# Two-layer trunk: convolution, attention, retention and gated feed-forward branches

A Trainium2 kernel in Tile, and a series of changes to it. Each change is traced through the code, then its result is given.

`trunk` runs two layers; `Stream` brings each layer's packed weights (`wpack`) from DRAM in units of eight 128-column blocks, and ScalarE and GpSimd split every unit into a `hi` and a `lo` tile. `slot` takes one unit, prepares later ones with `ahead()`, runs postponed work, and calls `gemm`, which accumulates three TensorE passes per block of a unit into a `psA` tile that VectorE evicts. Attention, retention, convolution and the normalisations `gn_side` and `ln_side` are generators in `side` and `extra`; `tick()` advances them in the middle of each `gemm` and, outside the `w_ffn_down` loop, before it. Tile slots (12 of `qpool`, 16 of tag `w`, 3 of `raw`, 2 each of `hi` and `lo`) are granted at first write and freed after the last access. The traces take each engine to follow the written order, as `tc.manual_schedule()` asks, so a wait is harmless when what it waits for does not, directly or through other waits, stand behind the waiting instruction.

## The inputs

The reference program's inputs, by name, type and shape:

~~~text
x_prompt: float32 [1, 512, 1024]
x_sample: float32 [1, 32, 1024]
state_conv: float32 [2, 1, 30, 512]
state_ret: float32 [2, 1, 8, 64, 64]
cache_fox_k: float32 [2, 1, 256, 8, 64]
cache_fox_v: float32 [2, 1, 256, 8, 64]
cache_fox_logf: float32 [2, 1, 256, 8]
state_ffn_conv: float32 [2, 1, 2, 2816]
g_mix: float32 [2, 1024]
w_in: float32 [2, 1024, 7688]
b_fgate: float32 [2, 8]
w_dw_conv: float32 [2, 31, 512]
b_dw_conv: float32 [2, 512]
ln_conv_g: float32 [2, 512]
ln_conv_b: float32 [2, 512]
w_conv_out: float32 [2, 512, 1024]
gn_ret_g: float32 [2, 512]
w_ret_out: float32 [2, 512, 1024]
g_q_fox: float32 [2, 64]
g_k_fox: float32 [2, 64]
w_fox_out: float32 [2, 512, 1024]
w_out: float32 [2, 1024, 1024]
g_ffn: float32 [2, 1024]
w_ffn_up: float32 [2, 1024, 5632]
w_ffn_dw: float32 [2, 3, 2816]
b_ffn_dw: float32 [2, 2816]
w_ffn_down: float32 [2, 2816, 1024]
~~~

## The kernel

This version passes the check below.

~~~python
import math
from collections import deque
from contextlib import ExitStack
import numpy as np
import concourse.bass as bass
import concourse.tile as tile
from concourse import mybir
from concourse._compat import with_exitstack
F32 = mybir.dt.float32
F32R = mybir.dt.float32r
AF = mybir.ActivationFunctionType
ALU = mybir.AluOpType
AX = mybir.AxisListType
P = 128
DEPTH = 2
D = 1024
NS = 32
NP = 512
T = NS + NP
HN = T // 2
PAST = 256
EPS = 1e-6
SQH = math.sqrt(0.5)
BIG = 1.0e30
UW = 1024
NFF = 22
HFF = 11
NB = 7
CU = 30 + NS + 30 + NP
CO = CU - 30
C_COS, C_SIN = 0, T
C_M2 = 2 * T
C_DQ = C_M2 + 8 * P
C_KD = C_DQ + 4 * P
C_SD = C_KD + 16
C_ID = C_SD + 8
C_TRI = C_ID + P
C_BLK = C_TRI + P
C_MSK = C_BLK + P
C_SMK = C_MSK + P
C_ALL = C_SMK + NS
P_GM = 0
P_DW = P_GM + 8
P_DB = P_DW + 4 * 31
P_LG = P_DB + 4
P_LB = P_LG + 4
P_GN = P_LB + 4
P_GQ = P_GN + 4
P_GK = P_GQ + 1
P_GF = P_GK + 1
P_FW = P_GF + 8
P_FB = P_FW + NFF * 3
P_BF = P_FB + NFF
P_ALL = P_BF + 8
BRANCH = [("g", 0), ("g", 1), ("g", 2), ("g", 3), ("y", 0), ("g", 4), ("g", 5), ("y", 2), ("g", 6), ("g", 7), ("y", 4), ("y", 6)]
BRANCH_STEPS = [BRANCH, BRANCH, BRANCH[:4] + [("r", i) for i in range(4)] + BRANCH[4:]]
def layer_units():
    units = []
    def full(name, col):
        units.append([(name, k, col) for k in range(8)])
    def w_in(col, n):
        for j in range(n):
            full("w_in", col + j * P)
    def branch(gate, name):
        def y(m):
            units.append([(name, k, mm * P) for mm in (m, m + 1) for k in range(4)])
        for kind, i in BRANCH_STEPS[gate]:
            if kind == "y":
                y(i)
            elif kind == "r":
                full("w_in", 2560 + i * P)
            else:
                full("w_in", 4616 + gate * D + i * P)
    w_in(512, 4)
    w_in(0, 4)
    w_in(3072, 12)
    w_in(1024, 12)
    branch(2, "w_fox_out")
    branch(0, "w_conv_out")
    branch(1, "w_ret_out")
    for m in range(8):
        full("w_out", m * P)
    for half in range(2):
        for j in range(half * HFF, (half + 1) * HFF):
            full("w_ffn_up", j * P)
            full("w_ffn_up", (NFF + j) * P)
        blocks = [("w_ffn_down", half * HFF + k, m * P) for m in range(8) for k in range(HFF)]
        units.extend(blocks[i : i + 8] for i in range(0, len(blocks), 8))
    return units
UNITS = layer_units()
NU = len(UNITS)
@with_exitstack
def trunk(ctx, tc, x_in, wpack, wff, consts, params, s_conv, s_ret, s_cache, s_clf, s_ffn,
          y_out, o_conv, o_ret, o_fk, o_fv, o_lf, o_ffn):
    nc = tc.nc
    PS = bass.MemoryType.PSUM
    mm = nc.tensor.matmul
    act = nc.scalar.activation
    vtt = nc.vector.tensor_tensor
    stt = nc.vector.scalar_tensor_tensor
    gtt = nc.gpsimd.tensor_tensor
    dma = nc.sync.dma_start
    cpool = ctx.enter_context(tc.tile_pool(name="cpool", bufs=1))
    qpool = ctx.enter_context(tc.tile_pool(name="qpool", bufs=12))
    wpool = ctx.enter_context(tc.tile_pool(name="wpool", bufs=16))
    spool = ctx.enter_context(tc.tile_pool(name="spool", bufs=2))
    upool = ctx.enter_context(tc.tile_pool(name="upool", bufs=2))
    dpool = ctx.enter_context(tc.tile_pool(name="dpool", bufs=2, space=bass.MemoryType.DRAM))
    psA = ctx.enter_context(tc.tile_pool(name="psA", bufs=2, space=PS))
    psS = ctx.enter_context(tc.tile_pool(name="psS", bufs=2, space=PS))
    psT = ctx.enter_context(tc.tile_pool(name="psT", bufs=1, space=PS))
    psO = ctx.enter_context(tc.tile_pool(name="psO", bufs=1, space=PS))
    def Q(dt=F32):
        return qpool.tile([P, 4, T], dt, tag="q", name="q")
    def Wt(n=T):
        t = wpool.tile([P, 608], F32, tag="w", name="w")
        return t[:, :n]
    def half(ap, h):
        return ap[:, h * HN : (h + 1) * HN]
    def two(ap):
        return ap.rearrange("p (h n) -> p h n", h=2)
    def psS_t():
        return psS.tile([P, 512], F32, tag="s", name="s")
    def psT_t():
        return psT.tile([P, 512], F32, tag="t", name="t")
    def psO_t():
        return psO.tile([P, 512], F32, tag="o", name="o")
    cst = cpool.tile([P, C_ALL], F32, name="cst")
    ident = cst[:, C_ID : C_ID + P]
    tri = cst[:, C_TRI : C_TRI + P]
    blk = cst[:, C_BLK : C_BLK + P]
    cosT = cst[:, C_COS : C_COS + T]
    sinT = cst[:, C_SIN : C_SIN + T]
    m2 = cst[:, C_M2 : C_M2 + 8 * P].rearrange("p (h n) -> p h n", h=8)
    dq = cst[:, C_DQ : C_DQ + 4 * P].rearrange("p (h n) -> p h n", h=4)
    kdp = cst[:, C_KD : C_KD + 8]
    kds = cst[:, C_KD + 8 : C_KD + 16]
    sdp = cst[:, C_SD : C_SD + 4]
    sds = cst[:, C_SD + 4 : C_SD + 8]
    cmask = cst[:, C_MSK : C_MSK + P]
    smask = cst[:, C_SMK : C_SMK + NS]
    o1024 = cpool.tile([P, P], F32, name="o1024")
    o512 = cpool.tile([P, P], F32, name="o512")
    ones = cpool.tile([P, P], F32, name="ones")
    epst = cpool.tile([P, 1], F32, name="epst")
    nc.vector.memset(o1024, 1.0 / 1024)
    nc.vector.memset(o512, 1.0 / 512)
    nc.vector.memset(ones, 1.0)
    nc.vector.memset(epst, EPS)
    class Stream:
        def __init__(self):
            self.at = 0
            self.raw = {}
            self.hl = {}
            self.nd = 0
            self.ns = 0
        def load(self, upto):
            while self.nd <= min(upto, DEPTH * NU - 1):
                r = upool.tile([P, UW], F32, tag="raw", name="raw", bufs=3)
                dma(r, wpack[self.nd])
                self.raw[self.nd] = r
                self.nd += 1
        def split(self, upto):
            while self.ns <= min(upto, DEPTH * NU - 1):
                self.load(self.ns)
                r = self.raw.pop(self.ns)
                hi = upool.tile([P, UW], F32R, tag="hi", name="hi")
                lo = upool.tile([P, UW], F32R, tag="lo", name="lo")
                act(hi, r, AF.Copy)
                gtt(lo, r, hi.bitcast(F32), op=ALU.subtract)
                self.hl[self.ns] = (hi, lo)
                self.ns += 1
        def take(self):
            u = self.at
            self.at += 1
            self.split(u)
            self.hl.pop(u - 1, None)
            hi, lo = self.hl[u]
            return [(hi[:, i * P : (i + 1) * P], lo[:, i * P : (i + 1) * P]) for i in range(8)]
        def ahead(self):
            self.load(self.at + 1)
            self.split(self.at)
    ws = Stream()
    side = deque()
    extra = deque()
    extra_n = [2]
    def step(q):
        while q:
            try:
                next(q[0])
                return
            except StopIteration:
                q.popleft()
    def tick():
        step(side)
        for _ in range(extra_n[0]):
            step(extra)
    def drain(q):
        while q:
            step(q)
    later = []
    def after(fn, lag=1):
        later.append([lag, fn])
    def run_later():
        now = [e for e in later if e[0] <= 1]
        keep = [e for e in later if e[0] > 1]
        later.clear()
        for e in keep:
            e[0] -= 1
        later.extend(keep)
        for e in now:
            e[1]()
    def flush_later():
        while later:
            run_later()
    def gemm(blocks, rhs):
        acc = psA.tile([P, 2, 512], F32, tag="acc", name="acc")
        n = len(blocks)
        for i, (b, (xh, xl)) in enumerate(zip(blocks, rhs)):
            if isinstance(b, tuple):
                passes = ((b[0], xh), (b[0], xl), (b[1], xh))
            else:
                passes = ((b, xh), (b, xl))
            for h in range(2):
                for j, (w, x) in enumerate(passes):
                    mm(acc[:, h, :HN], w, half(x, h), start=(i == 0 and j == 0),
                       stop=(i == n - 1 and j == len(passes) - 1))
            if i == n // 2 - 1:
                tick()
        return acc[:, :, :HN]
    def slot(rhs, done):
        blocks = ws.take()
        ws.ahead()
        run_later()
        tick()
        done(gemm(blocks, rhs))
    def hl_split(hi, lo, src, scale=None):
        if scale is None:
            act(hi, src, AF.Copy)
            vtt(lo, src, hi.bitcast(F32), op=ALU.subtract)
        else:
            act(hi, src, AF.Copy, scale=scale)
            stt(lo, src, scale, hi.bitcast(F32), op0=ALU.mult, op1=ALU.subtract)
    def rsqrt(out, v):
        n = v.shape[-1]
        y0 = Wt(n)
        act(y0, v, AF.Abs_reciprocal_sqrt, bias=epst)
        y2 = Wt(n)
        act(y2, y0, AF.Square, scale=SQH)
        stt(y2, v, EPS, y2, op0=ALU.add, op1=ALU.mult)
        stt(out, y2, 1.5, y0, op0=ALU.subtract, op1=ALU.mult, reverse0=True)
    class Norm:
        def __init__(self, g):
            self.g = g
            self.hi = [Q(F32R) for _ in range(2)]
            self.lo = [Q(F32R) for _ in range(2)]
            self.ss = spool.tile([P, T], F32, tag="ss", name="ss", bufs=1)
            self.R = None
        def feed(self, k, x):
            hi, lo = self.rhs()[k]
            hl_split(hi, lo, x, self.g[:, k : k + 1])
            if k == 0:
                act(self.ss, x, AF.Square)
            else:
                sq = Wt()
                act(sq, x, AF.Square)
                gtt(self.ss, self.ss, sq, op=ALU.add)
        def finish(self):
            self.R = spool.tile([P, T], F32, tag="R", name="R", bufs=1)
            for h in range(2):
                p = psS_t()[:, :HN]
                mm(p, o1024, half(self.ss, h), start=True, stop=True)
                rsqrt(half(self.R, h), p)
        def rhs(self):
            return [(self.hi[k // 4][:, k % 4, :], self.lo[k // 4][:, k % 4, :]) for k in range(8)]
        def evict(self, out, acc, scale=None):
            if scale is None:
                vtt(two(out), acc, two(self.R), op=ALU.mult)
            else:
                stt(two(out), acc, scale, two(self.R), op0=ALU.mult, op1=ALU.mult)
    x_src = x_in
    par = spool.tile([P, P_ALL], F32, tag="par", name="par")
    dma(par, params[0])
    ws.load(0)
    norm = Norm(par[:, P_GM : P_GM + 8])
    for k in range(8):
        xk = Wt()
        dma(xk, x_in[:, k, :])
        if k == 1:
            dma(cst, consts)
        if k == 3:
            ws.load(1)
        norm.feed(k, xk)
        if k == 1:
            ws.split(0)
    for l in range(DEPTH):
        after(norm.finish)
        R_norm = norm
        rhs = norm.rhs()
        par_l = par
        def pcol(i, par_l=par_l):
            return par_l[:, i : i + 1]
        bt = []
        def glu_b(acc):
            t = Wt()
            R_norm.evict(t, acc)
            act(t, t, AF.Tanh, scale=0.5)
            bt.append(t)
        us = []
        def glu_a(acc):
            j = len(us)
            t = bt[j]
            a = Wt()
            R_norm.evict(a, acc, 0.5)
            u = Wt(CU)
            dma(u[:, 0:30], s_conv[l][:, j, :])
            nc.gpsimd.memset(u[:, 30 + NS : 60 + NS], 0.0)
            stt(u[:, 30 : 30 + NS], t[:, 0:NS], 1.0, a[:, 0:NS], op0=ALU.add, op1=ALU.mult)
            stt(u[:, 60 + NS : CU], t[:, NS:T], 1.0, a[:, NS:T], op0=ALU.add, op1=ALU.mult)
            us.append(u)
            after(lambda: (dma(o_conv[l, 1][:, j, :], u[:, NS : NS + 30]),
                           dma(o_conv[l, 0][:, j, :], u[:, CU - 30 : CU])))
        cacc = []
        def conv_side():
            for j in range(4):
                u = us[j]
                c = Wt(CO)
                w = P_DW + j * 31
                nc.vector.tensor_scalar(c, u[:, 0:CO], pcol(w), pcol(P_DB + j), op0=ALU.mult, op1=ALU.add)
                yield
                for k in range(1, 31):
                    stt(c, u[:, k : k + CO], pcol(w + k), c, op0=ALU.mult, op1=ALU.add)
                    yield
                cacc.append(c)
        for _ in range(4):
            slot(rhs, glu_b)
        for _ in range(4):
            slot(rhs, glu_a)
        extra.append(conv_side())
        fw = spool.tile([P, 8, 8], F32, tag="fw", name="fw", bufs=1)
        dma(fw, wff[l])
        fwr = Q(F32R).rearrange("p a n -> p (a n)")[:, : 8 * P].rearrange("p (k m) -> p k m", k=8)
        nc.gpsimd.memset(fwr.bitcast(F32), 0.0)
        act(fwr[:, :, 0:8], fw, AF.Copy)
        vtt(fwr[:, :, 32:40], fw, fwr[:, :, 0:8].bitcast(F32), op=ALU.subtract)
        run_later()
        tick()
        facc = gemm([fwr[:, k, :] for k in range(8)], rhs)
        zf = Wt()
        vtt(two(zf)[0:64], facc[0:64], two(R_norm.R)[0:64], op=ALU.mult)
        LG = spool.tile([P, 8, NB], F32, tag="LG", name="LG", bufs=1)
        CM = spool.tile([P, 8, NB], F32, tag="CM", name="CM", bufs=1)
        cscr = dpool.tile([8 * NB, P], F32, tag="cscr", name="cscr")
        def logf_1():
            t = psT_t()
            for b in range(4):
                nc.tensor.transpose(t[:, b * 64 : b * 64 + 64], zf[0:64, NS + b * P : NS + (b + 1) * P],
                                    ident[0:64, 0:64])
            nc.tensor.transpose(t[0:NS, 256:320], zf[0:64, 0:NS], ident[0:64, 0:64])
            z = spool.tile([P, 8, 5], F32, tag="lz", name="lz", bufs=1)
            nc.vector.memset(z, 0.0)
            tv = t[:, :256].rearrange("p (b c) -> p c b", b=4)
            bf = par_l[:, P_BF : P_BF + 8]
            zp = z[:, :, 0:4]
            vtt(zp, tv[:, 0:8, :], bf[:, :, None].to_broadcast([P, 8, 4]), op=ALU.add)
            vtt(zp, tv[:, 32:40, :], zp, op=ALU.add)
            zs = z[0:NS, :, 4]
            vtt(zs, t[0:NS, 256:264], bf[0:NS], op=ALU.add)
            vtt(zs, t[0:NS, 288:296], zs, op=ALU.add)
            def sm(nm):
                return spool.tile([P, 8, 5], F32, tag="l" + nm, name="l" + nm, bufs=1)
            e, s, s2, pl = sm("e"), sm("s"), sm("s2"), sm("p")
            act(e, z, AF.Abs)
            act(e, e, AF.Exp, scale=-1.0)
            nc.vector.tensor_scalar(s, e, 2.0, None, op0=ALU.add)
            nc.vector.reciprocal(s, s)
            vtt(s, s, e, op=ALU.mult)
            vtt(s2, s, s, op=ALU.mult)
            nc.vector.tensor_scalar(pl, s2, 1.0 / 17, 1.0 / 15, op0=ALU.mult, op1=ALU.add)
            for d in (13, 11, 9, 7, 5, 3, 1):
                vtt(pl, pl, s2, op=ALU.mult)
                nc.vector.tensor_scalar(pl, pl, 1.0 / d, None, op0=ALU.add)
            stt(pl, s, 2.0, pl, op0=ALU.mult, op1=ALU.mult)
            stt(pl, z, 0.0, pl, op0=ALU.min, op1=ALU.subtract)
            nc.vector.memset(LG, 0.0)
            nc.vector.tensor_copy(LG[:, :, 0:4], pl[:, :, 0:4])
            nc.vector.tensor_copy(LG[0:NS, :, 6], pl[0:NS, :, 4])
            lp = spool.tile([P, 2, 8], F32, tag="lp", name="lp", bufs=1)
            dma(lp, s_clf[l])
            nc.vector.tensor_copy(LG[:, :, 4:6], lp.rearrange("p b h -> p h b"))
        def logf_2():
            dma(o_lf[l], LG)
            t = psT_t()
            lg = LG.rearrange("p h b -> p (h b)")
            mm(t[:, 0:56], tri, lg, start=True, stop=True)
            mm(t[:, 64:120], ones, lg, start=True, stop=True)
            tot = t[:, 64:120].rearrange("p (h b) -> p h b", b=NB)
            pf = spool.tile([P, 8, NB], F32, tag="pf", name="pf", bufs=1)
            nc.vector.memset(pf, 0.0)
            for b in (1, 2, 3, 5, 6):
                vtt(pf[:, :, b], tot[:, :, b - 1], pf[:, :, b - 1], op=ALU.add)
            vtt(CM, t[:, 0:56].rearrange("p (h b) -> p h b", b=NB), pf, op=ALU.add)
        def logf_3():
            t = psT_t()
            nc.tensor.transpose(t[0:56, 0:P], CM.rearrange("p h b -> p (h b)"), ident)
            ct = spool.tile([56, P], F32, tag="ct", name="ct", bufs=1)
            act(ct, t[0:56, 0:P], AF.Copy)
            dma(cscr, ct)
        after(logf_1, 1)
        after(logf_2, 3)
        after(logf_3, 4)
        cache = Q().rearrange("p a n -> p (a n)")[:, :2048]
        dma(cache, s_cache[l])
        kc = cache[:, :1024].rearrange("p (a n) -> p a n", a=4)
        vc = cache[:, 1024:].rearrange("p (a n) -> p a n", a=2)
        def qk_done(dst, j, gcol, scale, out):
            def done(acc):
                q = dst[:, j, :]
                R_norm.evict(q, acc)
                sq = Wt()
                act(sq, q, AF.Square)
                def fin():
                    y = Wt()
                    for h in range(2):
                        p = psS_t()[:, :HN]
                        mm(p, blk, half(sq, h), start=True, stop=True)
                        rsqrt(half(y, h), p)
                    stt(q, q, gcol, y, op0=ALU.mult, op1=ALU.mult)
                    if out is not None:
                        after(lambda: dma(out[:, j, :], q))
                after(fin)
            return done
        def v_done(vt, vs, j, out):
            def done(acc):
                v = Wt()
                R_norm.evict(v, acc)
                def fin():
                    if out is not None:
                        dma(out[:, j, :], v)
                    t = psT_t()
                    for b in range(4):
                        nc.tensor.transpose(t[:, b * P : (b + 1) * P], v[:, NS + b * P : NS + (b + 1) * P], ident)
                    s = psS_t()
                    nc.tensor.transpose(s[0:NS, 0:P], v[:, 0:NS], ident)
                    act(vt[:, :, j * P : (j + 1) * P], t.rearrange("p (b n) -> p b n", b=4), AF.Copy)
                    act(vs[0:NS, j * P : (j + 1) * P], s[0:NS, 0:P], AF.Copy)
                after(fin)
            return done
        def vtile():
            return Q().rearrange("p a n -> p (a n)")[:, :2048].rearrange("p (b n) -> p b n", b=4)
        gq8 = spool.tile([P, 1], F32, tag="gq8", name="gq8")
        nc.vector.tensor_scalar(gq8, pcol(P_GQ), 0.125, None, op0=ALU.mult)
        fq = Q()
        for j in range(4):
            slot(rhs, qk_done(fq, j, gq8, None, None))
        fk = Q()
        for j in range(4):
            slot(rhs, qk_done(fk, j, pcol(P_GK), None, o_fk[l]))
        fv = vtile()
        fvs = spool.tile([P, 512], F32, tag="vs", name="vs")
        for j in range(4):
            slot(rhs, v_done(fv, fvs, j, o_fv[l]))
        foh, fol = [], []
        def fox_side():
            cqs = spool.tile([P, 2], F32, tag="cqs", name="cqs", bufs=1)
            cks = [Wt(PAST + NS) for _ in range(2)]
            for g in range(2):
                for i in range(4):
                    h = g * 4 + i
                    dma(cks[g][i * NS : (i + 1) * NS, :],
                        cscr[h * NB + 4 : h * NB + 7, :].rearrange("b n -> (b n)")[None, : PAST + NS]
                        .to_broadcast([NS, PAST + NS]))
                    dma(cqs[i * NS : (i + 1) * NS, g : g + 1],
                        cscr[h * NB + 6, 0:NS].rearrange("(n one) -> n one", one=1))
            ckp = {}
            def ck(h):
                if h not in ckp:
                    t = wpool.tile([P, 512], F32, tag="ck", name="ck", bufs=4)
                    dma(t, cscr[h * NB : h * NB + 4, :].rearrange("b n -> (b n)")[None, :].to_broadcast([P, 512]))
                    ckp[h] = t
                return ckp[h]
            yield
            def softmax(L, n):
                mn = spool.tile([P, 1], F32, tag="mn", name="mn", bufs=4)
                nc.vector.tensor_reduce(mn, L[:, :n], axis=AX.X, op=ALU.min)
                sm = spool.tile([P, 1], F32, tag="sm", name="sm", bufs=4)
                act(L[:, :n], L[:, :n], AF.Exp, scale=-1.0, bias=mn, accum_out=sm)
                rs = spool.tile([P, 1], F32, tag="rs", name="rs", bufs=4)
                nc.vector.reciprocal(rs, sm)
                nc.vector.tensor_scalar(L[:, :n], L[:, :n], rs, None, op0=ALU.mult)
            def s_scores(it):
                g = it["g"]
                p = psS_t()
                for i in range(4):
                    h = g * 4 + i
                    r = (h % 2) * 64
                    o = p[i * NS : (i + 1) * NS]
                    mm(o[:, 0:PAST], fq[r : r + 64, h // 2, 0:NS], kc[r : r + 64, h // 2, :], start=True, stop=True,
                       tile_position=(r, i * NS))
                for i in range(4):
                    h = g * 4 + i
                    r = (h % 2) * 64
                    o = p[i * NS : (i + 1) * NS]
                    mm(o[:, PAST : PAST + NS], fq[r : r + 64, h // 2, 0:NS], fk[r : r + 64, h // 2, 0:NS],
                       start=True, stop=True, tile_position=(r, i * NS))
                n = PAST + NS
                L = Wt(512)
                it["L"] = L
                stt(L[:, :n], cks[g], cqs[:, g : g + 1], p[:, :n], op0=ALU.subtract, op1=ALU.subtract)
                vtt(L[:, PAST:n], L[:, PAST:n], smask, op=ALU.add)
                softmax(L, n)
            def s_trans(it):
                L = it["L"]
                t = psT_t()
                nc.tensor.transpose(t[:, 0:P], L[:, 0:P], ident)
                nc.tensor.transpose(t[:, P : 2 * P], L[:, P : 2 * P], ident)
                nc.tensor.transpose(t[0:NS, 2 * P : 3 * P], L[:, PAST : PAST + NS], ident)
                pt = Wt(512)
                act(pt[:, : 2 * P], t[:, : 2 * P], AF.Copy)
                act(pt[0:NS, 2 * P : 3 * P], t[0:NS, 2 * P : 3 * P], AF.Copy)
                it["pt"] = pt
            def s_pv(it):
                g = it["g"]
                pt = it["pt"]
                o = psO_t()
                for pr in range(2):
                    for b in range(3):
                        for e in range(2):
                            i = pr * 2 + e
                            h = g * 4 + i
                            kk = P if b < 2 else NS
                            vv = vc[:, b, h * 64 : h * 64 + 64] if b < 2 else fvs[0:NS, h * 64 : h * 64 + 64]
                            mm(o[e * 64 : e * 64 + 64, pr * NS : (pr + 1) * NS], vv,
                               pt[0:kk, b * P + i * NS : b * P + (i + 1) * NS], start=(b == 0), stop=(b == 2))
                src = o[:, 0 : 2 * NS].rearrange("p (a n) -> p a n", a=2)
                hl_split(foh[0][:, 2 * g : 2 * g + 2, 0:NS], fol[0][:, 2 * g : 2 * g + 2, 0:NS], src)
            def p_scores(it):
                h, qb = it["h"], it["qb"]
                r = (h % 2) * 64
                n = (qb + 1) * P
                c = ck(h)
                p = psS_t()
                mm(p[:, :n], fq[r : r + 64, h // 2, NS + qb * P : NS + n], fk[r : r + 64, h // 2, NS : NS + n],
                   start=True, stop=True)
                L = Wt(512)
                it["L"] = L
                stt(L[:, :n], c[:, :n], CM[:, h, qb : qb + 1], p[:, :n], op0=ALU.subtract, op1=ALU.subtract)
                vtt(L[:, n - P : n], L[:, n - P : n], cmask, op=ALU.add)
                softmax(L, n)
            def p_trans(it):
                n = (it["qb"] + 1) * P
                t = psT_t()
                for b in range(it["qb"] + 1):
                    nc.tensor.transpose(t[:, b * P : (b + 1) * P], it["L"][:, b * P : (b + 1) * P], ident)
                pt = Wt(512)
                act(pt[:, :n], t[:, :n], AF.Copy)
                it["pt"] = pt
            obank = {}
            def p_pv(it):
                h, qb = it["h"], it["qb"]
                if h % 2 == 0:
                    it["mate"]["even"] = it
                    return
                ev = it["even"]
                if qb == 0:
                    obank[0] = psO_t()
                o = obank[0]
                for b in range(qb + 1):
                    for e, x in ((0, ev), (1, it)):
                        mm(o[e * 64 : e * 64 + 64, qb * P : (qb + 1) * P], fv[:, b, (h - 1 + e) * 64 : (h + e) * 64],
                           x["pt"][:, b * P : (b + 1) * P], start=(b == 0), stop=(b == qb))
                if qb == 3:
                    hl_split(foh[0][:, h // 2, NS:T], fol[0][:, h // 2, NS:T], o)
            items = [dict(f=(s_scores, s_trans, s_pv), g=g) for g in range(2)]
            for pr in range(4):
                for qb in range(4):
                    a = dict(f=(p_scores, p_trans, p_pv), h=2 * pr, qb=qb)
                    b = dict(f=(p_scores, p_trans, p_pv), h=2 * pr + 1, qb=qb)
                    a["mate"] = b
                    items += [a, b]
            foh.append(Q(F32R))
            fol.append(Q(F32R))
            n = len(items)
            for k in range(n + 3):
                if 0 <= k - 3 < n:
                    it = items[k - 3]
                    it["f"][2](it)
                if 0 <= k - 2 < n:
                    it = items[k - 2]
                    it["f"][1](it)
                if k < n:
                    it = items[k]
                    it["f"][0](it)
                yield
        def rot_done(dst, j):
            def done(acc):
                q = dst[:, j, :]
                R_norm.evict(q, acc)
                def swap():
                    w = Wt()
                    for r in range(4):
                        dma(w[r * 32 : r * 32 + 32, :], dst[(r ^ 1) * 32 : (r ^ 1) * 32 + 32, j, :])
                    def fin():
                        gtt(w, w, sinT, op=ALU.mult)
                        vtt(q, q, cosT, op=ALU.mult)
                        gtt(q, q, w, op=ALU.add)
                    after(fin)
                after(swap)
            return done
        def after_v():
            side.append(fox_side())
        after(after_v, 2)
        rq = Q()
        for j in range(4):
            slot(rhs, rot_done(rq, j))
        rk = Q()
        for j in range(4):
            slot(rhs, rot_done(rk, j))
        rv = vtile()
        rvs = spool.tile([P, 512], F32, tag="vs", name="vs")
        for j in range(4):
            slot(rhs, v_done(rv, rvs, j, None))
        rgt = []
        def rg_done(j):
            def done(acc):
                z = Wt()
                R_norm.evict(z, acc)
                t = Wt()
                act(t, z, AF.Tanh, scale=0.5)
                stt(rgt[0][:, j, :], t, 1.0, z, op0=ALU.add, op1=ALU.mult)
            return done
        rout, ret_done = [], []
        def ret_side():
            st = spool.tile([P, 4, 64], F32, tag="st", name="st")
            dma(st, s_ret[l])
            chunks = [(0, NS, None)] + [(NS + n * P, P, n) for n in range(4)]
            yield
            for c0, c, n in chunks:
                vsrc = rvs[0:NS] if n is None else rv[:, n, :]
                As = []
                for e in range(2):
                    s = psS_t()
                    r = e * 64
                    for pr in range(4):
                        mm(s[:c, pr * P : pr * P + c], rk[r : r + 64, pr, c0 : c0 + c],
                           rq[r : r + 64, pr, c0 : c0 + c], start=True, stop=True)
                    A = Wt(512)
                    vtt(A.rearrange("p (h n) -> p h n", h=4)[:c, :, :c],
                        s.rearrange("p (h n) -> p h n", h=4)[:c, :, :c], m2[:c, e * 4 : e * 4 + 4, :c], op=ALU.mult)
                    As.append(A)
                t = psT_t()
                for pr in range(4):
                    nc.tensor.transpose(t[:c, pr * P : (pr + 1) * P], rk[:, pr, c0 : c0 + c], ident)
                ke = Wt(512)
                kd = kds if n is None else kdp
                vtt(ke.rearrange("p (h n) -> p h n", h=8)[:c], t.rearrange("p (h n) -> p h n", h=8)[:c],
                    kd[:c, :, None].to_broadcast([c, 8, 64]), op=ALU.mult)
                inter = n != 0
                if inter:
                    qi = Wt(512).rearrange("p (h n) -> p h n", h=4)
                    gtt(qi[:, :, :c], rq[:, :, c0 : c0 + c], dq[:, :, :c], op=ALU.mult)
                yield
                o = psO_t()
                kv = psT_t()
                for pr in range(4):
                    for e in range(2):
                        h = pr * 2 + e
                        mm(o[e * 64 : e * 64 + 64, pr * P : pr * P + c], vsrc[:c, h * 64 : h * 64 + 64],
                           As[e][:c, pr * P : pr * P + c], start=True, stop=not inter)
                    if inter:
                        for e in range(2):
                            r = e * 64
                            mm(o[r : r + 64, pr * P : pr * P + c], st[r : r + 64, pr, :], qi[r : r + 64, pr, :c],
                               start=False, stop=True)
                for pr in range(4):
                    for e in range(2):
                        h = pr * 2 + e
                        mm(kv[e * 64 : e * 64 + 64, pr * 64 : pr * 64 + 64], ke[:c, h * 64 : h * 64 + 64],
                           vsrc[:c, h * 64 : h * 64 + 64], start=True, stop=True)
                nst = spool.tile([P, 4, 64], F32, tag="st", name="st")
                kvv = kv[:, :256].rearrange("p (a n) -> p a n", a=4)
                if n == 0:
                    nc.vector.tensor_copy(nst, kvv)
                else:
                    sd = sds if n is None else sdp
                    vtt(nst, st, sd[:, :, None].to_broadcast([P, 4, 64]), op=ALU.mult)
                    vtt(nst, kvv, nst, op=ALU.add)
                st = nst
                act(rq[:, :, c0 : c0 + c], o.rearrange("p (a n) -> p a n", a=4)[:, :, :c], AF.Copy)
                if n is None:
                    dma(o_ret[l, 1], st)
                if n == 3:
                    dma(o_ret[l, 0], st)
                yield
            ret_done.append(True)
        def gn_side():
            roh, rol = Q(F32R), Q(F32R)
            rout.extend((roh, rol))
            for j in range(4):
                o = rq[:, j, :]
                sq = Wt()
                for h in range(2):
                    p = psS_t()[:, :HN]
                    mm(p, blk, half(o, h), start=True, stop=True)
                    vtt(half(o, h), half(o, h), p, op=ALU.subtract)
                act(sq, o, AF.Square)
                yield
                y = Wt()
                for h in range(2):
                    p = psS_t()[:, :HN]
                    mm(p, blk, half(sq, h), start=True, stop=True)
                    rsqrt(half(y, h), p)
                stt(o, o, pcol(P_GN + j), y, op0=ALU.mult, op1=ALU.mult)
                gtt(o, o, rgt[0][:, j, :], op=ALU.mult)
                yield
                hl_split(roh[:, j, :], rol[:, j, :], o, 0.5)
        cout = []
        def ln_side():
            HC = CO // 2
            s = Wt(CO)
            gtt(s, cacc[0], cacc[1], op=ALU.add)
            gtt(s, s, cacc[2], op=ALU.add)
            gtt(s, s, cacc[3], op=ALU.add)
            yield
            for h in range(2):
                p = psS_t()[:, :HC]
                sl = slice(h * HC, (h + 1) * HC)
                mm(p, o512, s[:, sl], start=True, stop=True)
                for j in range(4):
                    vtt(cacc[j][:, sl], cacc[j][:, sl], p, op=ALU.subtract)
            yield
            s = Wt(CO)
            act(s, cacc[0], AF.Square)
            for j in range(1, 4):
                q = Wt(CO)
                act(q, cacc[j], AF.Square)
                gtt(s, s, q, op=ALU.add)
            yield
            y = Wt(CO)
            for h in range(2):
                p = psS_t()[:, :HC]
                sl = slice(h * HC, (h + 1) * HC)
                mm(p, o512, s[:, sl], start=True, stop=True)
                rsqrt(y[:, sl], p)
            while not ret_done:
                yield
            ch, cl = Q(F32R), Q(F32R)
            cout.extend((ch, cl))
            for j in range(4):
                z = cacc[j]
                gtt(z, z, y, op=ALU.mult)
                act(z, z, AF.Identity, scale=pcol(P_LG + j), bias=pcol(P_LB + j))
                t = Wt(CO)
                act(t, z, AF.Tanh, scale=0.5)
                o = Wt()
                stt(o[:, 0:NS], t[:, 0:NS], 1.0, z[:, 0:NS], op0=ALU.add, op1=ALU.mult)
                stt(o[:, NS:T], t[:, 30 + NS : CO], 1.0, z[:, 30 + NS : CO], op0=ALU.add, op1=ALU.mult)
                hl_split(ch[:, j, :], cl[:, j, :], o, 0.5)
                yield
        def branch(gate, src):
            first, last = gate == 2, gate == 1
            gates = {}
            def g_done(m):
                def done(acc):
                    t = Wt()
                    R_norm.evict(t, acc)
                    act(t, t, AF.Tanh, scale=0.5)
                    gates[m] = t
                return done
            def y_done(m, acc):
                t = gates.pop(m)
                mg = merged[m // 4][:, m % 4, :]
                if first:
                    stt(two(mg), two(t), 1.0, acc, op0=ALU.add, op1=ALU.mult)
                else:
                    stt(two(t), two(t), 1.0, acc, op0=ALU.add, op1=ALU.mult)
                    vtt(mg, mg, t, op=ALU.add)
                if last:
                    hl_split(mh[m // 4][:, m % 4, :], ml[m // 4][:, m % 4, :], mg, 0.5)
            def y_rhs():
                a, b = src
                return [(a[:, k, :], b[:, k, :]) for k in range(4)]
            for kind, m in BRANCH_STEPS[gate]:
                if kind == "g":
                    slot(rhs, g_done(m))
                    if m == 3:
                        need()
                elif kind == "r":
                    slot(rhs, rg_done(m))
                else:
                    blocks = ws.take()
                    ws.ahead()
                    run_later()
                    for e in range(2):
                        tick()
                        y_done(m + e, gemm(blocks[4 * e : 4 * e + 4], y_rhs()))
        merged = []
        fsrc = []
        def need():
            drain(side)
            fsrc.extend((foh[0], fol[0]))
            rgt.append(Q())
            merged.extend((Q(), Q()))
            drain(extra)
            extra.append(ln_side())
            extra_n[0] = 1
            side.append(ret_side())
        branch(2, fsrc)
        def need():
            drain(side)
            drain(extra)
            extra_n[0] = 2
            side.append(gn_side())
        branch(0, cout)
        def need():
            drain(side)
            flush_later()
            mh.extend((Q(F32R), Q(F32R)))
            ml.extend((Q(F32R), Q(F32R)))
        mh, ml = [], []
        branch(1, rout)
        if True:
            xres = {}
            def xload(m):
                if m < 8:
                    xres[m] = Wt()
                    dma(xres[m], x_src[:, m, :])
            xload(0)
            xload(1)
            xs = [Q(), Q()]
            norm = Norm(par_l[:, P_GF : P_GF + 8])
            mrhs = [(mh[k // 4][:, k % 4, :], ml[k // 4][:, k % 4, :]) for k in range(8)]
            def wo_done(m):
                def done(acc):
                    x = xs[m // 4][:, m % 4, :]
                    vtt(two(x), acc, two(xres.pop(m)), op=ALU.add)
                    norm.feed(m, x)
                return done
            for m in range(8):
                xload(m + 2)
                slot(mrhs, wo_done(m))
            R_norm = norm
            rhs = norm.rhs()
            after(norm.finish)
        fb = spool.tile([P, NFF, 2, 2], F32, tag="fb", name="fb")
        sf = spool.tile([P, NFF, 2], F32, tag="sf", name="sf")
        dma(sf, s_ffn[l])
        if l + 1 < DEPTH:
            par = spool.tile([P, P_ALL], F32, tag="par", name="par")
            dma(par, params[l + 1])
            x_next = dpool.tile([P, 8, T], F32, tag="xn", name="xn", bufs=1)
        else:
            x_next = y_out
        FA = 2 + NS + 2 + NP
        FO = FA - 2
        for hf in range(2):
            gh = [Q(F32R) for _ in range(3)]
            gl = [Q(F32R) for _ in range(3)]
            ger = {}
            def a_done(j):
                def done(acc):
                    a = Wt(FA)
                    Rt = two(R_norm.R)
                    nc.gpsimd.tensor_copy(a[:, 0:2], sf[:, j, :])
                    nc.gpsimd.memset(a[:, 2 + NS : 4 + NS], 0.0)
                    vtt(a[:, 2 : 2 + NS], acc[:, 0, 0:NS], Rt[:, 0, 0:NS], op=ALU.mult)
                    vtt(a[:, 4 + NS : 4 + HN], acc[:, 0, NS:HN], Rt[:, 0, NS:HN], op=ALU.mult)
                    vtt(a[:, 4 + HN : FA], acc[:, 1, :], Rt[:, 1, :], op=ALU.mult)
                    nc.gpsimd.tensor_copy(fb[:, j, 1, :], a[:, NS : NS + 2])
                    nc.gpsimd.tensor_copy(fb[:, j, 0, :], a[:, FA - 2 : FA])
                    c = Wt(FO)
                    w = P_FW + j * 3
                    act(c, a[:, 0:FO], AF.Identity, scale=pcol(w), bias=pcol(P_FB + j))
                    stt(c, a[:, 1 : 1 + FO], pcol(w + 1), c, op0=ALU.mult, op1=ALU.add)
                    stt(c, a[:, 2 : 2 + FO], pcol(w + 2), c, op0=ALU.mult, op1=ALU.add)
                    act(c, c, AF.Gelu)
                    g = Wt()
                    vtt(g[:, 0:NS], c[:, 0:NS], R_norm.R[:, 0:NS], op=ALU.mult)
                    vtt(g[:, NS:T], c[:, 2 + NS : FO], R_norm.R[:, NS:T], op=ALU.mult)
                    ger[j] = g
                return done
            def b_done(j):
                def done(acc):
                    g = ger.pop(j)
                    i = j - hf * HFF
                    vtt(two(g), acc, two(g), op=ALU.mult)
                    hl_split(gh[i // 4][:, i % 4, :], gl[i // 4][:, i % 4, :], g)
                return done
            for j in range(hf * HFF, (hf + 1) * HFF):
                slot(rhs, a_done(j))
                slot(rhs, b_done(j))
            grhs = [(gh[k // 4][:, k % 4, :], gl[k // 4][:, k % 4, :]) for k in range(HFF)]
            if hf == 1 and l + 1 < DEPTH:
                norm = Norm(par[:, P_GM : P_GM + 8])
            blocks = []
            for m in range(8):
                while len(blocks) < HFF:
                    blocks += ws.take()
                    ws.ahead()
                run_later()
                acc = gemm(blocks[:HFF], grhs)
                blocks = blocks[HFF:]
                x = xs[m // 4][:, m % 4, :]
                vtt(two(x), acc, two(x), op=ALU.add)
                if hf == 1:
                    if l + 1 < DEPTH:
                        norm.feed(m, x)
                    after(lambda m=m, x=x: dma(x_next[:, m, :], x))
        after(lambda l=l, fb=fb: dma(o_ffn[l], fb))
        x_src = x_next
    flush_later()
def constants():
    c = np.zeros((P, C_ALL), np.float32)
    half = 32
    inv = np.exp(np.float32(-math.log(10000.0)) * np.arange(half, dtype=np.float32) / np.float32(half)).astype(np.float32)
    pos = np.concatenate([PAST + np.arange(NS), np.arange(NP)]).astype(np.float32)
    ang = (pos[:, None] * inv[None, :]).astype(np.float32).astype(np.float64)
    p = np.arange(P)
    c[:, C_COS : C_COS + T] = np.cos(ang)[:, p % 32].T
    sgn = np.where(p % 64 < 32, -1.0, 1.0)[:, None]
    c[:, C_SIN : C_SIN + T] = sgn * np.sin(ang)[:, p % 32].T
    h = np.arange(8)
    lg = np.log1p(-np.exp2(-5.0 - h)).astype(np.float32).astype(np.float64)
    j = np.arange(P)[:, None, None]
    i = np.arange(P)[None, None, :]
    m2 = np.exp(lg[None, :, None] * np.abs(i - j)) * 0.125
    m2 = np.where((j // 64) <= (i // 64), m2, 0.0)[:, [0, 2, 4, 6, 1, 3, 5, 7], :]
    c[:, C_M2 : C_M2 + 8 * P] = m2.reshape(P, 8 * P)
    hp = 2 * np.arange(4)[None, :] + (p[:, None] // 64)
    c[:, C_DQ : C_DQ + 4 * P] = np.exp(lg[hp][:, :, None] * (np.arange(P) + 1.0)).reshape(P, 4 * P)
    c[:, C_KD : C_KD + 8] = np.exp(lg[None, :] * (127.0 - p[:, None])) * 0.125
    c[:NS, C_KD + 8 : C_KD + 16] = np.exp(lg[None, :] * (NS - 1.0 - p[:NS, None])) * 0.125
    c[:, C_SD : C_SD + 4] = np.exp(lg[hp] * 128.0)
    c[:, C_SD + 4 : C_SD + 8] = np.exp(lg[hp] * float(NS))
    c[:, C_ID : C_ID + P] = np.eye(P)
    c[:, C_TRI : C_TRI + P] = p[:, None] <= p[None, :]
    c[:, C_BLK : C_BLK + P] = (p[:, None] // 64 == p[None, :] // 64) / 64.0
    c[:, C_MSK : C_MSK + P] = np.where(p[None, :] <= p[:, None], 0.0, BIG)
    c[:, C_SMK : C_SMK + NS] = np.where(np.arange(NS)[None, :] <= (p % NS)[:, None], 0.0, BIG)
    return c
def pack_inputs(a):
    L = DEPTH
    def cols(v, n):
        return v.reshape(L, n, P).transpose(0, 2, 1)
    x = np.concatenate([a["x_sample"][0], a["x_prompt"][0]], axis=0)
    out = {"x": x.T.reshape(8, P, T).transpose(1, 0, 2)}
    wp = np.empty((L, NU, P, UW), np.float32)
    for u, unit in enumerate(UNITS):
        for i, (name, k, col) in enumerate(unit):
            wp[:, u, :, i * P : (i + 1) * P] = a[name][:, k * P : (k + 1) * P, col : col + P]
    out["wpack"] = wp.reshape(L * NU, P, UW)
    out["wff"] = a["w_in"][:, :, 4608:4616].reshape(L, 8, P, 8).transpose(0, 2, 1, 3)
    out["consts"] = constants()
    pr = np.empty((L, P, P_ALL), np.float32)
    pr[:, :, P_GM : P_GM + 8] = cols(a["g_mix"], 8)
    pr[:, :, P_DW : P_DW + 124] = a["w_dw_conv"].reshape(L, 31, 4, P).transpose(0, 3, 2, 1).reshape(L, P, 124)
    pr[:, :, P_DB : P_DB + 4] = cols(a["b_dw_conv"], 4)
    pr[:, :, P_LG : P_LG + 4] = cols(a["ln_conv_g"], 4)
    pr[:, :, P_LB : P_LB + 4] = cols(a["ln_conv_b"], 4)
    pr[:, :, P_GN : P_GN + 4] = cols(a["gn_ret_g"], 4)
    pr[:, :, P_GQ] = np.concatenate([a["g_q_fox"]] * 2, axis=1)
    pr[:, :, P_GK] = np.concatenate([a["g_k_fox"]] * 2, axis=1)
    pr[:, :, P_GF : P_GF + 8] = cols(a["g_ffn"], 8)
    pr[:, :, P_FW : P_FW + 66] = a["w_ffn_dw"].reshape(L, 3, NFF, P).transpose(0, 3, 2, 1).reshape(L, P, 66)
    pr[:, :, P_FB : P_FB + NFF] = cols(a["b_ffn_dw"], NFF)
    pr[:, :, P_BF : P_BF + 8] = a["b_fgate"][:, None, :]
    out["params"] = pr
    out["s_conv"] = a["state_conv"][:, 0].reshape(L, 30, 4, P).transpose(0, 3, 2, 1)
    out["s_ret"] = a["state_ret"][:, 0].reshape(L, 4, P, 64).transpose(0, 2, 1, 3)
    kc = a["cache_fox_k"][:, 0].reshape(L, PAST, 4, P).transpose(0, 3, 2, 1).reshape(L, P, 1024)
    vc = a["cache_fox_v"][:, 0].reshape(L, 2, P, 512).transpose(0, 2, 1, 3).reshape(L, P, 1024)
    out["s_cache"] = np.concatenate([kc, vc], axis=2)
    out["s_clf"] = a["cache_fox_logf"][:, 0].reshape(L, 2, P, 8).transpose(0, 2, 1, 3)
    out["s_ffn"] = a["state_ffn_conv"][:, 0].reshape(L, 2, NFF, P).transpose(0, 3, 2, 1)
    return {k: np.ascontiguousarray(v, dtype=np.float32) for k, v in out.items()}
_INS = ["x", "wpack", "wff", "consts", "params", "s_conv", "s_ret", "s_cache", "s_clf", "s_ffn"]
_OUTS = [(P, 8, T), (DEPTH, 2, P, 4, 30), (DEPTH, 2, P, 4, 64), (DEPTH, P, 4, T), (DEPTH, P, 4, T),
         (DEPTH, P, 8, NB), (DEPTH, P, NFF, 2, 2)]
def unpack(r):
    L = DEPTH
    y = r[0].transpose(1, 0, 2).reshape(D, T).T
    res = [y[None, NS:], y[None, :NS]]
    tok = [r[i].transpose(0, 3, 2, 1).reshape(L, T, 8, 64) for i in (3, 4)]
    lf = r[5].transpose(0, 3, 1, 2)
    for g in range(2):
        sl = slice(NS, T) if g == 0 else slice(0, NS)
        res.append(r[1][:, g].transpose(0, 3, 2, 1).reshape(L, 1, 30, 512))
        res.append(r[2][:, g].transpose(0, 2, 1, 3).reshape(L, 1, 8, 64, 64))
        res.append(tok[0][:, None, sl])
        res.append(tok[1][:, None, sl])
        res.append(lf[:, :4].reshape(L, 1, NP, 8) if g == 0 else lf[:, 6, :NS].reshape(L, 1, NS, 8))
        res.append(r[6][:, :, :, g].transpose(0, 3, 2, 1).reshape(L, 1, 2, NFF * P))
    return tuple(np.ascontiguousarray(v) for v in res)
def kernel(**inputs):
    import concourse.bacc as bacc
    from concourse.bass_utils import run_bass_kernel_spmd
    packed = pack_inputs({k: np.asarray(v) for k, v in inputs.items()})
    nc = bacc.Bacc("TRN2", target_bir_lowering=False, num_devices=1)
    arrays, args = {}, []
    for name in _INS:
        arrays[f"in_{name}_dram"] = packed[name]
        args.append(nc.dram_tensor(f"in_{name}_dram", packed[name].shape, F32, kind="ExternalInput").ap())
    for i, shape in enumerate(_OUTS):
        args.append(nc.dram_tensor(f"out_{i}_dram", shape, F32, kind="ExternalOutput").ap())
    with tile.TileContext(nc) as tc:
        with tc.manual_schedule():
            trunk(tc, *args)
    r = run_bass_kernel_spmd(nc, [arrays], core_ids=[0])
    return unpack([r.results[0][f"out_{i}_dram"] for i in range(len(_OUTS))])
~~~

## The check

Each version is built for the chip and then run in the instruction-level simulator with its race detector on. The run must end, and the outputs must be finite and agree with the reference within bounds. A version can fail by a data race (a PSUM bank conflict among them), a semaphore race, a deadlock, NaN or inf, wrong values, a read of memory that it has not written, or a refusal by the build. The simulator fills memory that was never written with NaN and refuses most reads of bytes that still belong to an earlier tile. Tile gives a tile its slot at its first write; tiles of one tag take their slots in the order in which the code first writes them, while other ready work may be reordered; a deadlock over slots is found when the kernel is built.

## Change 1, to the kernel above

~~~diff
--- before.py
+++ after.py
@@ -102,9 +102,9 @@
     dma = nc.sync.dma_start
     cpool = ctx.enter_context(tc.tile_pool(name="cpool", bufs=1))
     qpool = ctx.enter_context(tc.tile_pool(name="qpool", bufs=12))
-    wpool = ctx.enter_context(tc.tile_pool(name="wpool", bufs=16))
+    wpool = ctx.enter_context(tc.tile_pool(name="wpool", bufs=15))
     spool = ctx.enter_context(tc.tile_pool(name="spool", bufs=2))
-    upool = ctx.enter_context(tc.tile_pool(name="upool", bufs=2))
+    upool = ctx.enter_context(tc.tile_pool(name="upool", bufs=3))
     dpool = ctx.enter_context(tc.tile_pool(name="dpool", bufs=2, space=bass.MemoryType.DRAM))
     psA = ctx.enter_context(tc.tile_pool(name="psA", bufs=2, space=PS))
     psS = ctx.enter_context(tc.tile_pool(name="psS", bufs=2, space=PS))
@@ -156,7 +156,7 @@
             self.ns = 0
         def load(self, upto):
             while self.nd <= min(upto, DEPTH * NU - 1):
-                r = upool.tile([P, UW], F32, tag="raw", name="raw", bufs=3)
+                r = upool.tile([P, UW], F32, tag="raw", name="raw", bufs=2)
                 dma(r, wpack[self.nd])
                 self.raw[self.nd] = r
                 self.nd += 1
@@ -178,8 +178,8 @@
             hi, lo = self.hl[u]
             return [(hi[:, i * P : (i + 1) * P], lo[:, i * P : (i + 1) * P]) for i in range(8)]
         def ahead(self):
-            self.load(self.at + 1)
-            self.split(self.at)
+            self.split(self.at + 1)
+            self.load(self.at + 3)
     ws = Stream()
     side = deque()
     extra = deque()
~~~

The change cuts `wpool` to 15 slots and `raw` to 2, raises `hi` and `lo` to 3 each, and makes `ahead()` split one unit further and load afterwards. Two things are to be checked: whether every first write of a tag `w` tile finds one of 15 slots without waiting on work behind it, and whether `hi`, `lo` and `raw` slots cover the units live after `ahead()`, including the `w_ffn_down` leftovers.

After `need()` in `branch(2)`, four `gates` and four `cacc` tiles are held. On the fourth tick `ret_side` adds two `As` and `ke` for `n == 0`, without `qi`, and `ln_side` adds `s`, `y` and the `y0`, `y2` of `rsqrt`: 15. In the third and fourth `"r"` slots the sum is 4 gates, 4 `cacc`, `y`, 4 of retention, and `z`, `t`: again 15. The fox phase peaks at 13. Every `w` first write therefore finds a slot freed by earlier code.

In slot u, `ahead()` splits u+2 into the `hi` and `lo` slots of u-1, whose `gemm` is past; the load of u+4 reuses the `raw` slot just split. Number the down units 0 to 10. At `m=2`, units 2 (two blocks left), 3 and 4 hold the slots while 5 and 6 await splitting. Those splits, and the loads behind them, wait for matmuls on units 2 and 3. That `gemm` reads only units 2 to 4, whose splits waited on nothing past `m=1`, and `side` and `extra` are empty. The waits end, and at every other `m` too a split waits at most for the `gemm` that follows it, which reads only units split before that step. In SBUF `upool` grows by 4,096 bytes per partition and `wpool` shrinks by 2,432; the pools then take 212,576 bytes of the about 208 KiB (212,992 bytes) that the Trainium skill, page "SBUF — State Buffer", gives as usable.

Verdict: it passes the check.

Result: the version passed the check.

## Change 2, to the kernel above

~~~diff
--- before.py
+++ after.py
@@ -742,8 +742,7 @@
                 sl = slice(h * HC, (h + 1) * HC)
                 mm(p, o512, s[:, sl], start=True, stop=True)
                 rsqrt(y[:, sl], p)
-            while not ret_done:
-                yield
+            yield
             ch, cl = Q(F32R), Q(F32R)
             cout.extend((ch, cl))
             for j in range(4):
~~~

The change replaces the loop in `ln_side` that yields until `ret_done` is set by a single `yield`. Two things are to be checked: whether `ch` and `cl` can obtain `qpool` slots at their new place in the code without waiting on work ordered behind them, and whether the `w` tiles of `ln_side` and `ret_side`, first written in their new interleaving, can all be released within 16 slots.

Count ticks from `need()` in `branch(2)`. `ln_side` now reaches `ch, cl` on its fifth step, tick 5, in the third `"r"` slot. The `qpool` tiles held there are four of the norm, `foh`, `fol`, `rq`, `rk`, `rv` and `rgt[0]`: 10, so `ch` and `cl` make 12. `merged[0]` is first written by `y_done(0)`, after tick 10. On tick 10 `ret_side` runs the first half of its last chunk, the final read of `rk`, so 11 are held and `merged[0]` is the twelfth. `rv` is last read on tick 11, before `merged[1]` is written in the `("y", 4)` step. No first write waits on later code.

For `w`, tick 4 has 4 gates, 4 `cacc`, two `As`, `ke`, `s`, `y`, `y0` and `y2`: 15. On tick 6 `cacc[0]` is already finished: 4 gates, 3 `cacc`, `y`, `t`, `o` and 4 retention tiles make 14. Ticks 7 and 8 retire the last two `cacc` tiles, so 16 slots are enough throughout.

Verdict: it passes the check.

Result: the version passed the check.

## Change 3, on top of change 1

~~~diff
--- before.py
+++ after.py
@@ -178,8 +178,8 @@
             hi, lo = self.hl[u]
             return [(hi[:, i * P : (i + 1) * P], lo[:, i * P : (i + 1) * P]) for i in range(8)]
         def ahead(self):
-            self.split(self.at + 1)
-            self.load(self.at + 3)
+            self.load(self.at + 1)
+            self.split(self.at)
     ws = Stream()
     side = deque()
     extra = deque()
~~~

The change makes `ahead()` load unit `self.at + 1` and then split unit `self.at`, keeping 2 `raw` slots, 3 `hi` and `lo` slots and 15 `wpool` slots. Two things are to be checked: whether each `raw` load finds a slot whose split precedes it in the code, and whether the `hi` and `lo` slots free up in time when the `w_ffn_down` loop calls `take()` twice before one `gemm`.

In slot u, `ahead()` has `self.at` equal to u+1, so it loads u+2 and then splits u+1. The two `raw` slots hold u+1, not yet split, and u, which the previous `ahead()` split. The load of u+2 takes the slot of u. At the start, unit 2 takes the slot of unit 0, split inside the `k == 1` step. Each load thus reuses a slot whose split stands earlier in the code.

An ordinary slot keeps only u and u+1 in `hi` and `lo`. Number the down units 0 to 10, eight blocks each, eleven per `gemm`. Before the `gemm` of `m=0`, units 0, 1 and 2 fill the three slots. At `m=2`, two blocks of unit 2 remain and the two `take()` calls bring units 3 and 4; splitting 5 would be a fourth. Its `act(hi, r, AF.Copy)` waits for the first two blocks of that `gemm`, which need unit 2 alone, long since split. The load of 6 precedes it and needs only the split of 4, which got the slot unit 1 left after `m=1`. `m=5` repeats the pattern with units 6 to 9.

Verdict: it passes the check.

Result: the version passed the check.

## Change 4, to the kernel above

~~~diff
--- before.py
+++ after.py
@@ -75,6 +75,7 @@
     w_in(0, 4)
     w_in(3072, 12)
     w_in(1024, 12)
+    w_in(2560, 4)
     branch(2, "w_fox_out")
     branch(0, "w_conv_out")
     branch(1, "w_ret_out")
@@ -102,7 +103,7 @@
     dma = nc.sync.dma_start
     cpool = ctx.enter_context(tc.tile_pool(name="cpool", bufs=1))
     qpool = ctx.enter_context(tc.tile_pool(name="qpool", bufs=12))
-    wpool = ctx.enter_context(tc.tile_pool(name="wpool", bufs=16))
+    wpool = ctx.enter_context(tc.tile_pool(name="wpool", bufs=17))
     spool = ctx.enter_context(tc.tile_pool(name="spool", bufs=2))
     upool = ctx.enter_context(tc.tile_pool(name="upool", bufs=2))
     dpool = ctx.enter_context(tc.tile_pool(name="dpool", bufs=2, space=bass.MemoryType.DRAM))
~~~

The change inserts four `w_in` units at column 2560 before `branch(2, "w_fox_out")` in `layer_units` and raises `wpool` to 17 slots. Two things are to be checked: whether the order and count of `UNITS` match the `ws.take()` calls that `trunk` makes in each layer, and whether 17 `w` slots fit in SBUF beside the other pools.

Each layer of `trunk` calls `ws.take()` 146 times: 32 before the branches, 40 in them, 8 for `w_out` and 66 in the feed-forward part. `layer_units` now lists 150 units. Unit 32, column 2560, goes to the first gate slot of `branch(2)`, and everything after it is shifted by four. `wpack` holds 300 units, so no index runs out; the fault would be wrong values, visible only in a run.

The size of each pool follows from its tags and `bufs`, and the build must place the pools before anything can run, so their size is tested first. Per partition, tiles padded to 32 bytes, `cpool` takes 14,336 bytes, `qpool` 12 × 8,704 = 104,448, `wpool` 17 × 2,432 + 4 × 2,048 = 49,536, and `spool` 16,352. The Trainium skill, page "SBUF — State Buffer", gives about 208 KiB usable, which leaves about 28,200. `upool` needs three `raw`, two `hi` and two `lo` tiles of 4,096 bytes, 28,672 in all. By this count it is about 500 bytes short, and the pool cannot be placed.

Verdict: the build refuses it.

Result: the version was refused by the build.

~~~text
ValueError: Not enough space for pool "upool" with 28 kb per partition, max_allocated=0 in MemoryType.SB. There was 27.5 kb per partition left
  Pool allocated at kernel.py:108
  line 1008, in kernel: trunk(tc, *args)
~~~

## Change 5, to the kernel above

~~~diff
--- before.py
+++ after.py
@@ -178,8 +178,8 @@
             hi, lo = self.hl[u]
             return [(hi[:, i * P : (i + 1) * P], lo[:, i * P : (i + 1) * P]) for i in range(8)]
         def ahead(self):
-            self.load(self.at + 1)
-            self.split(self.at)
+            self.split(self.at + 1)
+            self.load(self.at + 3)
     ws = Stream()
     side = deque()
     extra = deque()
~~~

The change makes `ahead()` split through unit `self.at + 1` and then load through `self.at + 3`, with the pools left as they are. Two things are to be checked: whether three `raw` slots let the deeper loads proceed without holding up later transfers on `nc.sync`, and whether two `hi` and two `lo` slots let that split wait for the current unit's `gemm` without blocking work this `gemm` needs.

In slot u, `ahead()` splits u+2 and loads u+4. The three `raw` slots then hold u+2, u+3 and u+4, and the last reuses the slot of u+1, split one slot earlier. Each load waits only on a split written before it, so it is held up only while that split is.

The new `hi` of u+2 finds both slots held by u and u+1, and waits for the last matmul of the coming `gemm` that reads the `hi` of u. Take the fourth `rq` slot, u = 23. `act(hi, r, AF.Copy)` for unit 25 waits for unit 23. The tick before that `gemm` runs `fox_side` with k=3, whose `s_trans` writes `pt` of item 1 by `act`, behind the waiting split. The tick after four blocks runs k=4, whose `s_pv` reads that `pt` on TensorE.

The Trainium skill, page "PSUM — Partial Sum Buffer", makes ScalarE strict FIFO and starts matmuls in program order. So blocks 4 to 7 wait for `s_pv`, `s_pv` for `pt`, `pt` for the split of 25, and that split for blocks 4 to 7. The next slot's load of unit 28 also stops: 25, 26 and 27 keep all three `raw` slots.

Verdict: it deadlocks.

Result: the version deadlocked.

~~~text
DeadlockException: Deadlock detected!
Tile hi_2001 (needed by I-2003, InstActivation from kernel.py::169) is waiting for a slot of tag 'hi' (without tag= or offset=, a tile's tag is its name) of pool 'upool' (bufs=2); all of that tag's slots are held by hi_1787, hi_1892.
Tile raw_2141 (needed by I-2142, InstDMACopy from kernel.py::160) is waiting for a slot of tag 'raw' (without tag= or offset=, a tile's tag is its name) of pool 'upool' (bufs=3); all of that tag's slots are held by raw_1791, raw_1896, raw_2005.
If the tiles on a line above must be live at the same time, raise bufs= for their tag or give some of them another tag.
  line 1005, in kernel: with tile.TileContext(nc) as tc:
~~~

## Change 6, to the kernel above

~~~diff
--- before.py
+++ after.py
@@ -156,7 +156,7 @@
             self.ns = 0
         def load(self, upto):
             while self.nd <= min(upto, DEPTH * NU - 1):
-                r = upool.tile([P, UW], F32, tag="raw", name="raw", bufs=3)
+                r = upool.tile([P, UW], F32, tag="raw", name="raw", bufs=2)
                 dma(r, wpack[self.nd])
                 self.raw[self.nd] = r
                 self.nd += 1
~~~

The change reduces the `raw` weight buffers in `Stream.load` from three slots to two. Two things are to be checked: whether the load of unit `self.at + 1` in `ahead()` always reuses a `raw` slot whose split comes earlier in the code, and whether a load that waits on a split, with two `take()` calls before one `w_ffn_down` `gemm`, holds back no transfer on `nc.sync` which that split needs.

In slot u, `self.at` is u+1: `ahead()` loads u+2 and then splits u+1. Before that load the two `raw` slots hold u+1, still unsplit, and u, split by the previous `ahead()`. The load of u+2 therefore takes the slot of u, whose `act` and `gtt` are earlier in the code. At the start, unit 1 has the second slot, and unit 2 takes the slot of unit 0, split in the `k == 1` step.

Number the down units 0 to 10. At `m=2`, two blocks of unit 2 are left and two `take()` calls follow. The first loads 5 and splits 4; with two `hi` slots held by 2 and 3, that split waits for the first two blocks of the coming `gemm`. The second loads 6 into the slot of `raw` unit 4, so `nc.sync` waits too. Unit 4 itself was loaded earlier, and those two blocks read only unit 2. Behind the waiting load stand `x_next` stores and later loads, which neither the split of 4 nor this `gemm` reads. `m=5` does the same with units 6 to 10, so each wait ends.

Verdict: it passes the check.

Result: the version passed the check.
